# A change to a kernel

A Trainium2 kernel in raw Bass. Each change is traced through the code before it is run; then its result is given, and at the end why.

## The inputs

From the reference program:

~~~python
D_MODEL = 1024
BATCH = 1
SEQ = 256
DEPTH = 2
DEC_BATCH = 8
DEC_SEQ = 1
PAST_LEN = 2048
PAGE_SIZE = 128
HEAD_DIM = 64
MIX_WIDTH = D_MODEL
X_HEADS = 4
X_WIDTH = X_HEADS * HEAD_DIM
TOK_WIDTH = MIX_WIDTH - X_WIDTH
N_MEM = 256
M_HEADS = 8
M_HEAD_DIM = TOK_WIDTH // M_HEADS
CONV_W = 4
MLSTM_CHUNK = 64
N_Q = TOK_WIDTH // HEAD_DIM
N_KV = 4
GROUP = N_Q // N_KV
KV_WIDTH = N_KV * HEAD_DIM
CMP_STRIDE = 16
CMP_LEN = 2 * CMP_STRIDE
SLC_BLOCK = 64
N_SEL = 16
WINDOW = 512
Q_BLOCK = 128
D_FF = 2816
N_EXPERTS = 8
TOP_K = 2
E_FF = 7 * D_MODEL // 4
N_A = (DEPTH + 1) // 2
N_B = DEPTH // 2
A_IN = 4 * TOK_WIDTH + 2 * M_HEADS + X_WIDTH
B_IN = TOK_WIDTH + 6 * KV_WIDTH + 3 * N_Q + X_WIDTH
RMS_EPS = 1e-6
NEG = -1e30
BIG = 1e9
kernel_name = 'hybrid_mlstm_nsa_memory_decoder_step'
~~~

The reference program's inputs, by name, type and shape:

~~~text
x_prompt: float32 [1, 256, 1024]
x_sample: float32 [8, 1, 1024]
cache_mem_k: float32 [2, 8, 256, 4, 64]
cache_mem_v: float32 [2, 8, 256, 4, 64]
state_mlstm_C: float32 [1, 8, 8, 96, 96]
state_mlstm_n: float32 [1, 8, 8, 96]
state_mlstm_m: float32 [1, 8, 8]
state_mlstm_conv: float32 [1, 8, 3, 1536]
cache_nsa: float32 [1, 160, 128, 4, 4, 64]
cache_nsa_win: float32 [1, 8, 512, 2, 4, 64]
page_table: int32 [8, 16]
mem_prompt: float32 [1, 256, 1024]
norm_mix: float32 [2, 1024]
norm_mem: float32 [2, 1024]
norm_ffn: float32 [2, 1024]
norm_final: float32 [1024]
w_mem_kv: float32 [2, 1024, 512]
w_in_a: float32 [1, 1024, 3344]
b_gate_a: float32 [1, 16]
conv_a: float32 [1, 4, 1536]
head_norm_a: float32 [1, 768]
w_in_b: float32 [1, 1024, 2596]
b_gate_b: float32 [1, 36]
w_cmp1: float32 [1, 2, 2048, 64]
w_cmp2: float32 [1, 2, 64, 64]
pe_cmp: float32 [1, 2, 32, 64]
w_out: float32 [2, 1024, 1024]
w_ffn_gu: float32 [1, 1024, 5632]
w_ffn_d: float32 [1, 2816, 1024]
w_router: float32 [1, 1024, 8]
w_moe_gu: float32 [1, 8, 1024, 3584]
w_moe_d: float32 [1, 8, 1792, 1024]
~~~

## The kernel

This version passes the check below. Parts that the changes do not touch are left out, as marked.

~~~python
from contextlib import ExitStack
import numpy as np
import concourse.bass as bass
from concourse import mybir
F32 = mybir.dt.float32
F32R = mybir.dt.float32r
I32 = mybir.dt.int32
ALU = mybir.AluOpType
ACT = mybir.ActivationFunctionType
AX = mybir.AxisListType
P = 128
D = 1024
KT = D // P
TP, TS = 256, 8
NT = TP + TS
HD = 64
MH, MD = 8, 96
TOK = MH * MD
NQ, NKV, GRP = 12, 4, 3
NMEM = 256
XH = 4
CW = 4
DFF, EFF, NE = 2816, 1792, 8
PAGE, NPAGES, NPOOL = 128, 16, 160
PAST = PAGE * NPAGES
WBUF = 512
CST = 16
NSEG = PAST // CST
NCMP = NSEG - 1
NBLK = PAST // 64
NSEL = 16
EPS = 1e-6
FAR = 1e30
SLOPES = [float(np.float32(2.0) ** np.float32(-8.0 * (h + 1) / NQ)) for h in range(NQ)]
RING = 3
SLOT = 4096
SHARED = {
# ... lines 38 to 60 stand in the diff
for _sem, _stages in SHARED.items():
# ... lines 62 to 80 left out
assert UNITS % USLOTS == 0 and UNITS % UHIGH == 0 and GUJ * GUC == EFF and 4 * GUK == KT
PROMPT = {stage: {28 + 4 * n + first: n for n in range(2 * NQ)} for stage, first in (
# ... lines 83 to 88 stand in the diff
    def add(name, a):
        a = np.asarray(a, np.float32).reshape(P, -1)
        CONSTS[name] = (sum(c.shape[1] for c in cols), a.shape[1])
# ... lines 92 to 94 left out
    sel = np.zeros((P, 8, P))
    for e in range(8):
        sel[e, e] = 1
# ... lines 98 to 134 left out
def bc(ap, axis, n):
    v = ap.unsqueeze(axis)
    shape = list(v.shape)
    shape[axis] = n
    return v.broadcast_to(tuple(shape))
# ... lines 140 to 180 left out
def build(nc, I, O):
    ctx = ExitStack()
    with ctx:
        def sb(name, shape, dt=F32):
            return ctx.enter_context(nc.sbuf_tensor(name, shape, dt))
# ... lines 186 to 191 left out
        def S(name):
            name = STAGE.get(name, (name,))[0]
            if name not in sems:
                sems[name] = ctx.enter_context(nc.semaphore(name))
            return sems[name]
        def done(name, n=1):
            sem, before = STAGE.get(name, (name, 0))
            return S(sem), before + n
        bank = [ctx.enter_context(nc.psum_tensor(f"bank{i}", [P, 512], F32)) for i in range(8)]
# ... lines 201 to 208 stand in the diff
        def C(name):
# ... lines 210 to 214 left out
        tri, grp, nsl = C("tri"), C("grp"), C("nsl")
        hsel, nsl4 = C("hsel"), C("nsl4")
        lower = C("lower")
        xT = sb("xT", [P, KT, NT])
        uT, uT_r = sb_split("uT", [P, KT, NT])
        rstd = sb("rstd", [P, NT])
        rtmp = sb("rtmp", [P, NT])
# ... lines 222 to 230 stand in the diff
        arena, arena_r = sb_split("arena", [P, nfree])
        top = [0]
        def area(*shape, base=arena):
            n = int(np.prod(shape[1:]))
            a = top[0]
            top[0] += n
            assert top[0] <= nfree, (top[0], nfree)
            v = base[0:shape[0], a:a + n]
            if len(shape) > 2:
                names = "abcd"[:len(shape) - 1]
                v = v.rearrange(f"p ({' '.join(names)}) -> p {' '.join(names)}",
                                **{x: s for x, s in zip(names[:-1], shape[1:-1])})
            return v
        def place():
            return top[0]
# ... lines 246 to 251 left out
        top[0] = 0
        sq = area(P, KT, NT)
        kept = place()
        top[0] = 0
# ... lines 256 to 279 left out
        top[0] = a_work
# ... lines 281 to 294 left out
        top[0] = late
# ... lines 296 to 303 left out
        top[0] = late
        mvs_a = area(P, TS, 2, 256)
        assert place() <= a_work
        top[0] = a_work
        mem_u_a = area(P, KT, NMEM)
        top[0] = a_work
# ... lines 310 to 314 left out
        top[0] = c_place
# ... lines 316 to 318 left out
        top[0] = kept
# ... lines 320 to 324 left out
        top[0] = 0
        ub = area(P, 2, KT, P, base=arena_r)
        top[0] = kept
# ... lines 328 to 332 left out
        top[0] = xslot_at
# ... lines 334 to 343 left out
        top[0] = 0
# ... lines 345 to 368 left out
        def unit_slot(c, base=ring, extra=xslot):
# ... lines 370 to 380 left out
        top[0] = kept
        mixT = area(P, 6, NT)
        kvS = area(TS, 6, 256)
        g12 = area(NQ, 3, TS)
        page_row = area(1, TS * NPAGES).bitcast(I32)
        q12 = area(P, TS, NKV, NQ)[HD:P]
        qblk = area(P, TS, 2, 32)
        sel4 = area(P, TS, 8)
        oc = area(P, TS, 2, 6)
# ... lines 390 to 403 left out
        top[0] = b_work
# ... lines 405 to 413 left out
        top[0] = b_work
# ... lines 415 to 417 left out
        cmpt = area(P, 2, 2, NQ, 16)
# ... lines 419 to 454 stand in the diff
        oP = sq.rearrange("p k n -> p (k n)")[:, 0:2 * TOK].rearrange("p (i c) -> p i c", i=2)
        memf, mkvf = memT.rearrange("p k n -> p (k n)"), mkv.rearrange("p k n -> p (k n)")
        dsel = memf[:, 0:512 + P]
        d12b = mkvf[0:NQ, 0:NSEG]
        top[0] = slc0
# ... lines 460 to 493 left out
            def link(ins, name=None, signal=True):
                if not signal:
                    return
                s = name or own
                counts[s] = counts.get(s, 0) + 1
                ins.then_inc(S(s), 1)
                eng.wait_ge(*done(s, counts[s]))
# ... lines 501 to 525 left out
        def by_gu(name, base=ring):
            s_, _ = ring_at.at[name]
            return base[:, s_, :].rearrange("p (k c) -> p k c", c=256)
        def by_dn(name, base=ring):
# ... lines 530 to 567 left out
        def mem_attend(pe, mm, tr, L, between=None):
# ... lines 569 to 636 left out
        def mem_attend_dve(dve, link, V, L):
# ... lines 638 to 668 left out
            mx, sm = small[0:XH, 64:72], small[0:XH, 72:80]
# ... lines 670 to 772 left out
        def memory_dve(dve, link, V):
# ... lines 774 to 780 left out
                    link(V.tensor_copy(xqz[r, :, h // 2, h], xq[r, h // 2, TP:NT]), "ms_q1" if h == XH - 1 else None)
# ... lines 782 to 785 left out
            def weigh(n):
# ... lines 787 to 797 left out
            def slot(t):
                mx, sm = small[:, 64:66], small[:, 66:68]
# ... lines 800 to 811 left out
                    link(V.tensor_tensor(pms, both, bc(mx, 2, NMEM), ALU.subtract), "ms_d1")
# ... lines 813 to 816 left out
                    link(V.tensor_tensor(pms, pms, bc(sm, 2, NMEM), ALU.mult), "ms_p1")
                if t == 14:
                    dve.wait_ge(*done("ms_pt1"))
                    link(V.tensor_copy(pmsT.rearrange("p a r m -> p (a r m)"), bank[3][:, :]), "ms_pte1")
# ... lines 821 to 825 left out
                    link(V.tensor_copy(mixm[r, h // 2, TP:NT], ov[r, :, 2 * (h // 2) + h % 2]), "mixm1" if h == XH - 1 else None)
# ... lines 827 to 848 left out
        def layer_b_pe(pe, mm, tr, got, norm):
# ... lines 850 to 910 left out
            def branch(s):
# ... lines 912 to 918 left out
                if s == BRANCH["scores"]:
# ... lines 920 to 925 left out
                    m.then_inc(S("pc_s0"), 1)
                if s == BRANCH["turn"]:
                    pe.wait_ge(*done("pc_w"))
# ... lines 929 to 931 left out
                    m.then_inc(S("pc_t"), 1)
                if s == BRANCH["out"]:
                    pe.wait_ge(*done("pc_te"))
# ... lines 935 to 937 left out
                    m.then_inc(S("pc_o"), 1)
            def scores(n):
# ... lines 940 to 944 left out
                else:
                    pe.wait_ge(*done("pc_oe"))
# ... lines 947 to 957 left out
            def values(n):
# ... lines 959 to 961 left out
                if n:
                    pe.wait_ge(S("p_oe"), n)
# ... lines 964 to 967 left out
# ... lines 968 to 973 stand in the diff
# ... lines 974 to 978 left out
            pe.wait_ge(S("p_oe"), 2 * NQ)
            compress_values(pe, mm, TS)
            for j in range(6):
# ... lines 982 to 985 left out
                m.then_inc(S("om_mm"), 1)
# ... lines 987 to 1006 stand in the diff
# ... lines 1007 to 1038 left out
            def vals(b):
# ... lines 1040 to 1045 stand in the diff
                           past_rows(b, c)[:, r, 256:512], r == 0, r == 3)
                for r in range(4):
# ... lines 1048 to 1057 stand in the diff
                    for n in range(6):
                        turn(10 * b + 10 + n)
                turn_weights_s(b)
                if b + 1 < TS:
                    for n in range(6, 10):
# ... lines 1063 to 1079 stand in the diff
                for br in range(2):
# ... lines 1081 to 1085 left out
            m.then_inc(S("cm_o"), 1)
            pe.wait_ge(*done("mixT"))
# ... lines 1088 to 1105 left out
            for n in range(6):
                i, half = n // 2, n % 2
# ... lines 1108 to 1110 left out
                m.then_inc(S("ur_mm"), 1)
            pe.wait_ge(*done("rank"))
# ... lines 1113 to 1142 left out
            def block_of(e, more):
                pe.wait_ge(S("m_ul"), e + 1)
                for c in range(4 * GUJ):
                    half, u, part = c // 8, c // 4 % 2, c % 4
# ... lines 1147 to 1205 left out
        STEPS = 16 * TS
# ... lines 1207 to 1232 left out
        def multiply_prompt(pe, mm):
            for kd in range(2):
                for part in range(2):
                    pe.wait_ge(S(f"xe{part}"), 2 * kd + 2)
                for i in range(8):
                    m = mm(acc(0, kd)[:, 0:64], pair(kd, i), xt0[:, kd, 64 * i:64 * i + 64], i == 0, i == 7)
                m.then_inc(S("cm"), 1)
        def compress_pe(pe, mm, tr, beside):
            def turn(t):
# ... lines 1242 to 1245 left out
                for part in range(2):
                    pe.wait_ge(S(f"xe{part}"), 4 + t - 1)
# ... lines 1248 to 1251 left out
            def mul(t):
                c, h, kd = phase(t)
                if t % 4 == 0:
                    for part in range(2):
                        pe.wait_ge(S(f"xe{part}"), 4 + t + 4)
# ... lines 1257 to 1261 left out
                m.then_inc(S("cm"), 1)
            turn(0)
            for t in range(STEPS + LATE):
# ... lines 1265 to 1272 left out
                    compress_values(pe, mm, c)
# ... lines 1274 to 1284 stand in the diff
            pe.wait_ge(S("kce"), c + 1)
            for r in range(1 if c else GRP):
                for g in range(NKV):
                    m = mm(bank[7][32 * r:32 * r + nv, HD * g:HD * g + HD], hs[:, 1, nv * g:nv * g + nv], w2[:, 1, :])
            m.then_inc(S("vv2"), 1)
        def compress_scores(pe, mm, c):
            b = c - 1
            pe.wait_ge(S("kve"), c + 1)
            if c == 1:
                pe.wait_ge(*done("q12"))
# ... lines 1295 to 1297 left out
            m.then_inc(S("cs_mm"), 1)
        def compress_add(dve, link, V, c, kd):
# ... lines 1300 to 1303 left out
                dve.wait_ge(S("vv2"), c)
# ... lines 1305 to 1310 stand in the diff
                for r in range(2):
                    link(V.tensor_copy(*piece0(n, 1, r)), "xe1", r == 1)
        def compress_dve(dve, link, V, beside):
            for t in range(STEPS + LATE):
                if t < STEPS:
                    dve.wait_ge(S("ct"), 4 + t + 1)
                    if t >= 8 and t % 4 == 0:
                        dve.wait_ge(S("cm"), 2 + t - 8)
# ... lines 1319 to 1331 left out
        def compress_keys_dve(dve, link, V, c):
# ... lines 1333 to 1338 left out
            else:
                if c >= 3:
                    dve.wait_ge(S("cs_mm"), c - 2)
# ... lines 1342 to 1351 left out
        def compress_scores_dve(dve, link, V, c):
            dve.wait_ge(S("cs_mm"), c)
# ... lines 1354 to 1387 left out
        def layer_b_dve(dve, link, V, norm):
# ... lines 1389 to 1397 left out
            link(V.tensor_tensor(g12, bank[4][0:NQ, 0:3 * TS].rearrange("p (c b) -> p c b", c=3), bc(gb12, 2, TS), ALU.add), "bg_ev")
# ... lines 1399 to 1426 left out
            link(V.tensor_copy(qrow[:, 512:TOK], bank[7][0:TS, 0:TOK - 512]), "qr_ev")
# ... lines 1428 to 1438 left out
            def branch(s):
# ... lines 1440 to 1455 left out
                    link(V.tensor_tensor(w, w, bc(mp, 3, 15), ALU.subtract), "pc_d0")
                if s == BRANCH["weigh"]:
                    dve.wait_ge(*done("gates", 3))
                    dve.wait_ge(*done("pc_e0"))
# ... lines 1460 to 1464 left out
                    link(V.tensor_tensor(w, w, bc(lp, 3, 15), ALU.mult), "pc_w")
                if s == BRANCH["out_ev"]:
                    o5 = oP.rearrange("p i (g r d) -> p i g r d", g=NKV, r=GRP)
                    dve.wait_ge(*done("pc_o"))
# ... lines 1469 to 1475 left out
                link(V.tensor_copy(qblk[64 * (g % 2):64 * (g % 2) + 64, :, g // 2, h], src), "q12" if h == NQ - 1 else None)
# ... lines 1477 to 1485 left out
            def weigh(n):
# ... lines 1487 to 1491 left out
            def out(n):
# ... lines 1493 to 1496 left out
                for br in range(2):
                    link(V.scalar_tensor_tensor(o, bank[4][:, HD * br:HD * br + HD], small[:, b0 + 2 + br:b0 + 3 + br], o,
# ... lines 1499 to 1504 stand in the diff
                    score(PROMPT["score"][s])
                if s in PROMPT["weigh"]:
                    weigh(PROMPT["weigh"][s])
# ... lines 1508 to 1513 left out
            for j in range(6):
                dve.wait_ge(*done("om_mm", j + 1))
# ... lines 1516 to 1550 stand in the diff
                if b >= 2:
# ... lines 1552 to 1557 left out
                link(V.tensor_tensor(v, v, bc(sel4[:, b, :], 2, 64), ALU.add))
                link(V.tensor_reduce(mneg4[:, 0, b:b + 1], s_[:, 0:512], AX.X, ALU.max, negate=True))
# ... lines 1560 to 1565 stand in the diff
                    dve.wait_ge(S("pv_mm"), b - 1)
                link(V.tensor_copy(pT4[:, b % 2, 0:512], bank[6][:, :]), signal=False)
                link(V.tensor_copy(pT4[:, b % 2, 512:512 + P], bank[4 + b % 2][:, P:2 * P]), "pt_ev")
# ... lines 1569 to 1575 stand in the diff
            link(V.tensor_reduce(m8, mall.rearrange("p (r c h) -> p r h c", r=2, c=4), AX.X, ALU.min))
            link(V.tensor_tensor(m8[:, :, 0:NQ], m8[:, :, 0:NQ], new_s, ALU.min))
            link(V.tensor_tensor(past8, bc(m8, 2, 4), mall.rearrange("p (r c h) -> p r c h", r=2, c=4), ALU.subtract))
            link(V.tensor_tensor(new8, m8[:, :, 0:NQ], new_s, ALU.subtract), "cm_d")
# ... lines 1580 to 1587 left out
            link(V.tensor_tensor(new8, new8, f8[:, :, 0:NQ], ALU.mult))
# ... lines 1589 to 1594 stand in the diff
            dve.wait_ge(*done("cm_o"))
# ... lines 1596 to 1602 left out
            def low_part(c, e):
# ... lines 1604 to 1608 left out
                V.tensor_tensor(unit_low(c), unit_slot(c), unit_high(c), ALU.subtract).then_inc(S("m_sp"), 1)
# ... lines 1610 to 1621 left out
            L_, E_ = lg[:, :, 0, :], lg[:, :, 1, :]
# ... lines 1623 to 1625 left out
            other, own = bc(L_, 2, NE), bc(L_, 3, NE)
# ... lines 1627 to 1632 left out
            link(V.tensor_scalar(chosen, l8, 2.0, None, ALU.is_lt), "rank")
# ... lines 1634 to 1636 left out
            link(V.tensor_tensor(E_, L_, bc(ws1, 2, NE), ALU.subtract), "rt_d")
# ... lines 1638 to 1662 left out
            link(V.tensor_scalar(yidx, slots, -1.0, None, ALU.add), "y_at")
# ... lines 1664 to 1730 left out
        def layer_b_act(act, link, f, root):
            root(3, NT)
            act.wait_ge(*done("bg_ev"))
# ... lines 1734 to 1738 left out
            def branch(s):
# ... lines 1740 to 1744 left out
                if s == BRANCH["expo"]:
                    act.wait_ge(*done("pc_d0"))
                    link(f(scp[:, :, :, 0:15], scp[:, :, :, 0:15], ACT.Exp), "pc_e0")
                if s == BRANCH["turned"]:
                    act.wait_ge(*done("pc_t"))
# ... lines 1750 to 1752 left out
            def expo(n):
# ... lines 1754 to 1760 left out
            def turned(n):
# ... lines 1762 to 1765 left out
                link(f(pT[:, n % 2, :, :].rearrange("p (a t) n -> p a (t n)", a=2)[:, :, 0:nk],
# ... lines 1767 to 1780 stand in the diff
                    link(f(s4[:, b % 2, a:z], s4[:, b % 2, a:z], ACT.Exp, bias=mneg4[:, r, b:b + 1], accum_out=sum4[:, r, b:b + 1]),
                         "s_e" if r else None)
            for n in range(10 * TS):
# ... lines 1784 to 1789 stand in the diff
            act.wait_ge(*done("cm_d"))
            link(f(ex8, ex8, ACT.Exp), "cm_e")
# ... lines 1792 to 1796 left out
            act.wait_ge(S("pv_mm"), TS)
# ... lines 1798 to 1800 left out
            act.wait_ge(*done("ur_0"))
            for n in range(6):
                i, cols = n // 2, slice(512 * (n % 2), 512 * (n % 2) + 512)
                b_ = bank[(4, 5, 0, 1, 6, 7)[n]]
                act.wait_ge(*done("ur_mm", n + 1))
                link(f(urow[:, 0, i, cols] if i < 2 else urow2[0:TS, cols], b_[0:(P if i < 2 else TS), :], ACT.Copy), "ur_hi")
            act.wait_ge(*done("rt_d"))
# ... lines 1808 to 1866 left out
        def layer_b_pool(pool, load, store):
# ... lines 1868 to 1891 left out
            pool.wait_ge(*done("mixm1"))
            load("ld_cmpt", cmpt.rearrange("p a i h n -> p (a i h n)"), I["cmp_prompt"])
# ... lines 1894 to 1902 stand in the diff
                window(b)
            pool.wait_ge(*done("wob_ev", KT))
            load("ld_wr", wr, I["w_router"][0].rearrange("(k p) e -> p k e", p=P))
            pool.wait_ge(*done("y_at"))
            def low_pooled(e):
                for c in POOLED:
                    pool.wait_ge(S("m_hi"), e * UNITS + c + 1)
                    nc.gpsimd.tensor_tensor(unit_low(c), unit_slot(c), unit_high(c), ALU.subtract).then_inc(S("m_sq"), 1)
            for e in range(BLOCKS - 1):
# ... lines 1912 to 1914 left out
                nc.gpsimd.tensor_scalar(slots, slots, -float(P), None, ALU.add).then_inc(S("oh_p"), 1)
                pool.wait_ge(S("oh_p"), e * 7 + 1)
                for r in range(2):
                    for i in range(3):
                        nc.gpsimd.tensor_scalar(eq[:, r, i, :], C("count"), slots[:, r, i:i + 1], None, ALU.is_equal).then_inc(S("oh_p"), 1)
# ... lines 1920 to 1930 left out
        def page_numbers(b):
            _, numbers = nc.values_load_multi_w_load_instructions(
                page_row[0:1, NPAGES * b:NPAGES * b + NPAGES], engines=(mybir.EngineType.SP,), min_val=0, max_val=NPOOL - 1,
                skip_runtime_bounds_check_because="the reference indexes its pool with the same table")
# ... lines 1935 to 1944 stand in the diff
                    half, u, part = c // 8, c // 4 % 2, c % 4
                    a = EFF * u + 2 * GUC * half
                    src = I["w_moe_gu"][0, e].rearrange("(k p) c -> p k c", p=P)[:, GUK * part:GUK * part + GUK, a:a + 2 * GUC]
                else:
                    first, n = DOWN0[c - 4 * GUJ], DOWNK[c - 4 * GUJ]
                    src = I["w_moe_d"][0, e].rearrange("(k p) c -> p k c", p=P)[:, first:first + n, :]
                sp.dma_start(unit_slot(c), src).then_inc(S(f"mw{s}"), 16)
# ... lines 1952 to 1959 stand in the diff
                load(c, 0)
            sp.wait_ge(*done("wob_ev", KT))
            sp.dma_start(gain_row, I["norm_final"].rearrange("(o d) -> o d", o=1).broadcast_to((P, D))).then_inc(S("ld_gain"), 16)
            sp.dma_start(scr_y[0:1, 0:16], y_e[0:1, 0:16]).then_inc(S("m_st"), 16)
            which = list(range(NE))
            for b in range(BLOCKS):
                for c in range(USLOTS, UNITS):
                    sp.wait_ge(*done("m_pe", b * UNITS + c - USLOTS + 1))
                    load(c, which[b])
                    if b and c == 10:
                        store_y(b - 1)
                if b == NE - 1:
                    sp.wait_ge(*done("m_ex"))
                    for i in range(BLOCKS - NE):
                        which.append(nc.values_load(ex4i[0:1, i:i + 1], engines=(mybir.EngineType.SP,), min_val=0, max_val=NE - 1,
                                                    skip_runtime_bounds_check_because="a count of experts, cut to the last one"))
                if b + 1 < BLOCKS:
                    for c in range(USLOTS):
                        sp.wait_ge(*done("m_pe", b * UNITS + UNITS - USLOTS + c + 1))
                        load(c, which[b + 1])
            store_y(BLOCKS - 1)
            for i in range(2):
                sp.wait_ge(*done(f"f_y{i}"))
                sp.dma_start(O["y_prompt"][0, P * i:P * i + P], y_o[:, i, :]).then_inc(S("st_y"), 16)
            sp.wait_ge(*done("f_y2"))
            sp.dma_start(O["y_sample"][:, 0], y_o[0:TS, 2, :]).then_inc(S("st_y"), 16)
            sp.wait_ge(S("st_y"), 48)
        @block.sync
        def _(sp):
# ... lines 1989 to 1997 left out
            def load(n):
                name, _, dmas = chunks[n]
                s, _ = ring_at.at[name]
                if n >= RING:
                    sem, value = chunks[n - RING][1]
                    sp.wait_ge(*done(sem, value))
                for off, parts, dims, src in dmas:
# ... lines 2005 to 2012 stand in the diff
            sp.wait_ge(*done("bkv_mm", 9))
            for b in range(TS):
                numbers = page_numbers(b)
                for half in range(2):
                    if b:
# ... lines 2018 to 2023 stand in the diff
                for l in range(8 * half, 8 * half + 8):
                    sp.dma_start(past_row(0, l), page_rows(numbers[l], 1)).then_inc(S("ld_g0"), 16)
# ... lines 2026 to 2051 stand in the diff
                s, loaded = ring_at.at[name]
                pe.wait_ge(S(f"w_in{s}"), loaded)
                return slot_view(name)
            def mm(out, lhsT, rhs, first=True, last=True, **kw_):
                return nc.tensor.matmul(out, lhsT, rhs, start=first, stop=last, **kw_)
            def tr(out, in_, n):
                return nc.tensor.transpose(out, in_, ident[0:n, 0:n])
# ... lines 2059 to 2197 left out
            for n in range(2 * MH):
                h, half = n // 2, n % 2
# ... lines 2200 to 2260 left out
        def _(dve):
# ... lines 2262 to 2362 left out
            def weigh(h):
# ... lines 2364 to 2480 left out
            def f(out, in_, fn, **kw_):
                return nc.scalar.activation(out, in_, fn, **kw_)
# ... lines 2483 to 2539 left out
        def _(pool):
            def load(name, dst, src, **kw_):
                pool.dma_start(dst, src, **kw_).then_inc(S(name), 16)
# ... lines 2543 to 2597 left out
    arrays, I, O = {}, {}, {}
# ... lines 2599 to 2604 left out
        I[name] = nc.dram_tensor(f"in_{name}", a.shape, mybir.dt.from_np(a.dtype), kind="ExternalInput").ap()
# ... lines 2606 to 2610 left out
~~~

## The check

Each version is built for the chip and then run in the instruction-level simulator with its race detector on. The run must end, and the outputs must be finite and agree with the reference within bounds. A version can fail by a data race, a semaphore race, a deadlock, NaN or inf, wrong values, a read of memory that it has not written, or a refusal by the build. The simulator fills memory that was never written with NaN and refuses most reads of bytes that still belong to an earlier tile.

## Change 1, to the kernel above

~~~diff
--- before.py
+++ after.py
@@ -38,23 +38,23 @@
     "proj_mm": (("g_mm", 3), ("qk_mm", 16), ("v_mm", 6), ("o_mm", 8), ("woa_mm", 8),
                 ("bg_mm", 3), ("bq_mm", 6), ("bkv_mm", 9), ("wob_mm", 8)),
     "turn_mm": (("set_mm", 17), ("cvh_mm", 1), ("cvo_mm", 4), ("bT_mm", 1), ("qks_mm", 1), ("ms_pt0", 1),
-                ("ms_pt1", 1), ("kd_mm", 8), ("kn_mm", 2), ("om_mm", 6), ("pct", 1), ("ur_mm", 6), ("xr_mm", 3)),
+                ("ms_pt1", 1), ("kd_mm", 8), ("kn_mm", 2), ("om_mm", 6), ("ur_mm", 6), ("xr_mm", 3)),
     "once_mm": (("mkT_mm0", 1), ("gb_mm", 1), ("hn_mm", 1), ("hn_bc", 8), ("ms_o0", 1), ("mkT_mm1", 1), ("ms_o1", 1), ("qr_mm", 1),
-                ("pc_s0", 1), ("pc_t", 1), ("pc_o", 1), ("im", 1), ("oc_mm", 1), ("cm_t", 1), ("cm_b", 1), ("cm_o", 1),
+                ("pc_s0", 1), ("pc_t", 1), ("pc_o", 1), ("im", 2), ("pct", 1), ("cm_t", 1), ("oc_mm", 1), ("cm_b", 1), ("cm_o", 1),
                 ("rt", 1), ("cum", 1)),
     "proj_ev": (("woa_ev", 8), ("bq_ev", 6), ("bkv_ev", 9), ("wob_ev", 8)),
     "turn_ev": (("set_ev", 17), ("cvo_ev", 4), ("kd_ev", 8), ("kn_ev", 2), ("om_ev", 6), ("ur_lo", 6)),
     "once_dve": tuple((n, 1) for n in (
         "pre0", "mt_s", "bd0", "qk_done", "n_s", "bd", "hsq", "ms_q0", "ms_d0", "ms_p0", "ms_pte0", "mixm0", "u_split0",
-        "bg_ev", "ms_q1", "ms_d1", "ms_p1", "ms_pte1", "mixm1", "qr_ev", "pc_d0", "q12", "pc_w", "pc_oe", "pc_d",
-        "pc_p", "pc_s", "imp", "pct_ev", "sel", "oc_ev", "pz0", "cm_d", "cm_f", "cm_g", "mixT", "ur_0", "rank", "rt_d", "y_at",
+        "bg_ev", "ms_q1", "ms_d1", "ms_p1", "ms_pte1", "mixm1", "qr_ev", "pc_d0", "q12", "pc_w", "pc_oe", "pz0", "pc_d", "pc_p", "imp", "sel", "pc_d1", "pc_p1", "imp1", "sel1",
+        "pct_ev", "cm_d", "cm_f", "oc_ev", "cm_g", "mixT", "ur_0", "rank", "rt_d", "y_at",
         "m_ex", "f_acc0", "f_acc1", "f_rc0", "f_y0", "f_rc1", "f_y1", "f_acc2", "f_rc2", "f_y2")),
     "copied": (("qk_ev", 16), ("v_ev", 6), ("o_ev", 8)),
     "unit_mm": (("ff_mm", 30), ("m_pe", 288)),
     "parts": (("ff_sp", 30), ("m_sp", 288)),
     "hidden": (("ff_h", 22), ("m_h", 48)),
     "gated": (("ff_si", 22), ("m_si", 48)),
-    "once_act": (("ms_e0", 1), ("gates", 3), ("ms_e1", 1), ("pc_e0", 1), ("pc_te", 1), ("pc_e", 1),
+    "once_act": (("ms_e0", 1), ("gates", 3), ("ms_e1", 1), ("pc_e0", 1), ("pc_te", 1), ("pc_e", 2),
                  ("cm_e", 1), ("rt_e", 1), ("f_ss0", 1), ("f_ss1", 1), ("f_rs0", 1), ("f_rs1", 1), ("f_ss2", 1), ("f_rs2", 1)),
 }
 STAGE = {}
@@ -83,6 +83,7 @@
     ("scores", 1), ("score", 3), ("expo", 5), ("turn", 6), ("weigh", 7), ("turned", 8), ("values", 9), ("out", 11))}
 BRANCH = {"mul": 2, "second": 4, "add": 5, "gelu": 6, "keys": 8, "keys_ev": 9, "values": 11, "values_ev": 12, "scores": 14,
           "less": 16, "expo": 18, "weigh": 20, "turn": 22, "turned": 24, "out": 26, "out_ev": 28}
+HALF = {"less": 83, "expo": 85, "weigh": 87, "sum": 88, "sum_ev": 89, "rank": (104, 107, 110, 113, 116, 119)}
 CONSTS = {}
 def _const_arrays():
     cols = []
@@ -201,8 +202,8 @@
         chunks = chunk_list(I)
         ring_at = Ring(chunks)
         by_name = {name: dmas for name, _, dmas in chunks}
-        scr_imp = nc.dram_tensor("scr_imp", (NKV, TS * 33), F32).ap()
-        scr_sel = nc.dram_tensor("scr_sel", (4, NKV, TS * 8), F32).ap()
+        scr_imp = nc.dram_tensor("scr_imp", (2, NKV, TS // 2 * 33), F32).ap()
+        scr_sel = nc.dram_tensor("scr_sel", (2, 4, NKV, TS // 2 * 8), F32).ap()
         scr_y = nc.dram_tensor("scr_y", (BLOCKS * P, D), F32).ap()
         ncst = I["consts"].shape[1]
         consts = sb("consts_sb", [P, ncst])
@@ -222,9 +223,10 @@
         gain = sb("gain", [P, 56])
         memT = sb("memT", [P, KT, NMEM])
         ring, ring_r = sb_split("ring", [P, RING, SLOT])
-        mkv = sb("mkv", [P, 2, 512])
-        mkT = sb("mkT", [P, 2, NMEM])
-        xq = sb("xq", [P, 2, NT])
+        mem_all = sb("mem_all", [P, 2 * 512 + 2 * NMEM + 2 * NT])
+        mkv = mem_all[:, 0:1024].rearrange("p (k n) -> p k n", k=2)
+        mkT = mem_all[:, 1024:1536].rearrange("p (k n) -> p k n", k=2)
+        xq = mem_all[:, 1536:1536 + 2 * NT].rearrange("p (k n) -> p k n", k=2)
         mixm = sb("mixm", [P, 2, NT])
         small = sb("small", [P, 512])
         nfree = nc.sbuf_bytes_remaining // 4 - 64
@@ -419,36 +421,30 @@
         assert place() <= slc0 + CST * 512
         top[0] = slc0 + CST * 512
         x_place = place()
-        xts = (ring[:, 1, SLOT // 2:SLOT], uT.rearrange("p k n -> p (k n)")[:, 0:SLOT // 2], area(P, SLOT // 2))
+        xts = (None, uT.rearrange("p k n -> p (k n)")[:, 0:SLOT // 2], area(P, SLOT // 2))
         xt0 = xts[2][:, 0:1024].rearrange("p (k n) -> p k n", k=2)
         hb = area(HD, 2, 512)
         hs = area(P, 2, 512)
         hs, kc = hs[0:HD], hs[HD:P]
         cmp_end = place()
-        v_place = place()
-        vcmp = area(P, TS, 256)
-        imp = area(NKV, TS, 33)
-        imp32 = area(32, 33)
-        sel32 = area(32, 33)
-        pc_place = place()
-        pc = area(NQ, TS, NSEG)
-        pcT = area(P, TS, NQ)
-        psum4 = uT.rearrange("p k n -> p (k n)")[0:NKV, 0:TS * NSEG].rearrange("p (b n) -> p b n", b=TS)
+        xts = (area(P, SLOT // 2),) + xts[1:]
         kv_place = max(place(), mem_end)
-        top[0] = v_place
-        qrow = area(TS, TOK)
-        qprod = area(TS, TOK)
-        assert place() <= v_place + TS * 256
-        top[0] = v_place
-        pcT3 = area(96, 8, P)
-        assert place() <= v_place + TS * 256
-        top[0] = pc_place
-        scp = area(P, 2, NQ, 32)
-        assert place() <= pc_place + TS * NSEG
-        top[0] = x_place
-        rank = area(32, 33, 33)
-        rank2 = area(32, 33, 33)
-        assert top[0] <= cmp_end
+        vcmp = ring[:, 1, 0:2048].rearrange("p (b d) -> p b d", b=TS)
+        pcT3 = ring[0:96, 1, 0:1024].rearrange("p (a q) -> p a q", a=8)
+        top[0] = SLOT + SLOT // 2
+        flat_ring = ring.rearrange("p s c -> p (s c)")
+        pc = area(NQ, TS, NSEG, base=flat_ring)
+        pcT = area(P, TS, NQ, base=flat_ring)
+        imp = area(NKV, TS, 33, base=flat_ring)
+        imp32 = area(16, 33, base=flat_ring)
+        sel32 = area(16, 33, base=flat_ring)
+        psum4 = area(NKV, TS // 2, NSEG, base=flat_ring)
+        assert place() <= 2 * SLOT
+        scp = flat_ring[:, SLOT + SLOT // 2:SLOT + SLOT // 2 + 768].rearrange("p (i h n) -> p i h n", i=2, h=NQ)
+        rank = memT.rearrange("p k n -> p (k n)")[0:16, 640:640 + 33 * 33].rearrange("p (a b) -> p a b", a=33)
+        rank2 = mem_all[0:16, 512:512 + 33 * 33].rearrange("p (a b) -> p a b", a=33)
+        qrow = memT.rearrange("p k n -> p (k n)")[0:TS, 640:640 + TOK]
+        qprod = sq.rearrange("p k n -> p (k n)")[0:TS, 1024:1024 + TOK]
         top[0] = kv_place
         kvP = area(P, 2, 6, 256)
         kdup = area(P, 2, NKV, TP)
@@ -968,6 +964,8 @@
                 m.then_inc(S("p_o"), 1)
             def prompt(s):
                 branch(s)
+                if s == HALF["sum"]:
+                    sum_groups(pe, mm, 0)
                 if s in PROMPT["scores"]:
                     scores(PROMPT["scores"][s])
                 if s in PROMPT["turn"]:
@@ -987,20 +985,17 @@
                 if j == 1:
                     compress_scores(pe, mm, TS)
             pe.wait_ge(*done("om_ev", 6))
-            pe.wait_ge(*done("pc_p"))
-            for i in range(2):
-                m = mm(bank[i][0:NKV, 0:4 * NCMP], grp[0:NQ, :], pc[:, 4 * i:4 * i + 4, 0:NCMP])
-            m.then_inc(S("im"), 1)
-            pe.wait_ge(*done("pc_s"))
-            for b in range(TS):
-                m = tr(bank[2][0:NCMP, NQ * b:NQ * b + NQ], pc[:, b, 0:NCMP], NQ)
-            m.then_inc(S("pct"), 1)
-            pe.wait_ge(*done("pct_ev"))
-            for b in range(TS):
-                for j in range(2):
-                    m = mm(bank[3][:, NQ * b + 6 * j:NQ * b + 6 * j + 6], vcmp[0:NCMP, b, P * j:P * j + P],
-                           pcT[0:NCMP, b, 6 * j:6 * j + 6])
-            m.then_inc(S("oc_mm"), 1)
+            def compressed_turn():
+                for b in range(TS):
+                    m = tr(bank[2][0:NCMP, NQ * b:NQ * b + NQ], pc[:, b, 0:NCMP], NQ)
+                m.then_inc(S("pct"), 1)
+            def compressed_values():
+                pe.wait_ge(*done("pct_ev"))
+                for b in range(TS):
+                    for j in range(2):
+                        m = mm(bank[3][:, NQ * b + 6 * j:NQ * b + 6 * j + 6], vcmp[0:NCMP, b, P * j:P * j + P],
+                               pcT[0:NCMP, b, 6 * j:6 * j + 6])
+                m.then_inc(S("oc_mm"), 1)
             def turn(n):
                 b, c, j, keys = key_rows(n)
                 if n % 10 == 0:
@@ -1040,6 +1035,8 @@
                 pe.wait_ge(S("pt_ev"), b + 1)
                 if b:
                     pe.wait_ge(S("o_s"), b)
+                else:
+                    pe.wait_ge(*done("imp1"))
                 for r in range(4):
                     for c in range(4):
                         mm(bank[7][32 * c:32 * c + 32, 0:256], pT4[:, b % 2, P * r + 32 * c:P * r + 32 * c + 32],
@@ -1048,10 +1045,9 @@
                     m = mm(bank[7][32 * r:32 * r + 32, 256:512], pT4[:, b % 2, 512 + 32 * r:512 + 32 * r + 32],
                            winb[b % 2][:, r, 256:512])
                 m.then_inc(S("pv_mm"), 1)
-            pe.wait_ge(*done("oc_ev"))
             for n in range(10):
                 turn(n)
-            pe.wait_ge(*done("pz0"))
+            sum_groups(pe, mm, 1)
             scores_s(0)
             for b in range(TS):
                 if b + 1 < TS:
@@ -1063,17 +1059,20 @@
                         turn(10 * b + 10 + n)
                     vals(b)
                     scores_s(b + 1)
+            compressed_turn()
             pe.wait_ge(S("kt_e"), 10 * TS)
             for br in range(2):
                 tr(bank[0][0:TS, P * br:P * br + P], mneg4[:, br, :], P)
                 m = tr(bank[0][0:TS, 256 + P * br:256 + P * br + P], sum4[:, br, :], P)
             m.then_inc(S("cm_t"), 1)
             vals(TS - 1)
+            compressed_values()
             pe.wait_ge(*done("cm_f"))
             for br in range(2):
                 m = tr(bank[1][:, TS * br:TS * br + TS], ex8[:, P * br:P * br + P], TS)
             m.then_inc(S("cm_b"), 1)
             pe.wait_ge(*done("cm_g"))
+            pe.wait_ge(*done("oc_ev"))
             pe.wait_ge(S("o_s"), TS)
             for j in range(2):
                 o = bank[2 + j][:, 0:6 * TS]
@@ -1274,11 +1273,16 @@
                 if c >= 2 and n == 0:
                     compress_scores(pe, mm, c - 1)
                 beside(t)
+        def sum_groups(pe, mm, half):
+            pe.wait_ge(*done(("pc_p", "pc_p1")[half]))
+            mm(bank[7][0:NKV, 0:4 * NCMP], grp[0:NQ, :], pc[:, 4 * half:4 * half + 4, 0:NCMP]).then_inc(S("im"), 1)
         def compress_keys(pe, mm, c):
             nv = segments(c) - 1
             pe.wait_ge(S("ge"), c + 1)
             if c >= 2:
                 pe.wait_ge(S("cse"), c - 1)
+            if c == 5:
+                pe.wait_ge(*done("imp"))
             mm(bank[7][0:HD, 0:NKV * nv], w2[:, 0, :], hs[:, 0, 0:NKV * nv]).then_inc(S("kv2"), 1)
         def compress_values(pe, mm, c):
             nv = segments(c) - 1
@@ -1305,6 +1309,42 @@
             o = hs[:, kd, 0:NKV * nv].rearrange("p (g n) -> p g n", g=NKV)
             link(V.tensor_tensor(o, acc(c, kd)[0:HD, 0:W].rearrange("p (g n) -> p g n", g=NKV)[:, :, 0:nv],
                                  hb[:, kd, 0:W].rearrange("p (g n) -> p g n", g=NKV)[:, :, 1:ns], ALU.add), "hs")
+        def pool_less(dve, link, V, half):
+            mx, p_ = small[0:NQ, 160 + 4 * half:164 + 4 * half], pc[:, 4 * half:4 * half + 4, 0:NCMP]
+            link(V.tensor_reduce(mx, p_, AX.X, ALU.max))
+            link(V.tensor_tensor(p_, p_, bc(mx, 2, NCMP), ALU.subtract), ("pc_d", "pc_d1")[half])
+        def pool_weigh(dve, link, V, half):
+            mx, p_ = small[0:NQ, 160 + 4 * half:164 + 4 * half], pc[:, 4 * half:4 * half + 4, 0:NCMP]
+            dve.wait_ge(*done("pc_e", half + 1))
+            link(V.tensor_reduce(mx, p_, AX.X, ALU.add))
+            link(V.reciprocal(mx, mx))
+            link(V.tensor_tensor(p_, p_, bc(mx, 2, NCMP), ALU.mult), ("pc_p", "pc_p1")[half])
+        def pool_sum(dve, link, V, half):
+            p_ = pc[:, 4 * half:4 * half + 4, 0:NCMP]
+            all_ = imp[:, 4 * half:4 * half + 4, :]
+            mid = all_[:, :, 1:31]
+            dve.wait_ge(*done("im", half + 1))
+            link(V.tensor_copy(psum4[:, :, 0:NCMP], bank[7][0:NKV, 0:4 * NCMP].rearrange("p (b n) -> p b n", b=4)))
+            link(V.memset(all_, 1e9))
+            link(V.tensor_reduce(mid, psum4[:, :, 3:123].rearrange("p b (j w) -> p b j w", w=4), AX.X, ALU.add))
+            link(V.tensor_tensor(mid, mid, psum4[:, :, 7:127].rearrange("p b (j w) -> p b j w", w=4)[:, :, :, 0], ALU.add),
+                 ("imp", "imp1")[half])
+            link(V.tensor_tensor(p_, p_, bc(g12[:, 0, 4 * half:4 * half + 4], 2, NCMP), ALU.mult))
+        def pool_rank(dve, link, V, half, part):
+            other, own = bc(imp32, 1, 33), bc(imp32, 2, 33)
+            if part == 0:
+                dve.wait_ge(S("ld_imp"), 16 * half + 16)
+                link(V.tensor_tensor(rank, other, own, ALU.is_gt))
+            if part == 1:
+                link(V.tensor_tensor(rank2, other, own, ALU.is_equal))
+            if part == 2:
+                link(V.tensor_tensor(rank2, rank2, lower[0:16, :].rearrange("p (a b) -> p a b", a=33), ALU.mult))
+            if part == 3:
+                link(V.tensor_tensor(rank, rank, rank2, ALU.add))
+            if part == 4:
+                link(V.tensor_reduce(sel32, rank, AX.X, ALU.add))
+            if part == 5:
+                link(V.tensor_scalar(sel32, sel32, float(NSEL), -FAR, ALU.is_ge, ALU.mult), ("sel", "sel1")[half])
         def compress_prompt_dve(dve, link, V):
             for n in range(4):
                 dve.wait_ge(S("ct"), n + 1)
@@ -1499,6 +1539,16 @@
                                                 ALU.mult, ALU.add), "p_oe" if br else None)
             def prompt(s):
                 branch(s)
+                if s == HALF["less"] - 1:
+                    link(V.memset(sel4, 0.0), "pz0")
+                if s == HALF["less"]:
+                    pool_less(dve, link, V, 0)
+                if s == HALF["weigh"]:
+                    pool_weigh(dve, link, V, 0)
+                if s == HALF["sum_ev"]:
+                    pool_sum(dve, link, V, 0)
+                if s in HALF["rank"]:
+                    pool_rank(dve, link, V, 0, HALF["rank"].index(s))
                 if 8 <= s < 8 + NQ:
                     spread_queries(s - 8)
                 if s in PROMPT["score"]:
@@ -1516,35 +1566,9 @@
                 link(V.tensor_copy(mixT[:, j, 0:TP], bank[j % 2][:, 0:TP]), "om_ev")
                 if j == 1:
                     compress_scores_dve(dve, link, V, TS)
-            mx, p_ = small[0:NQ, 160:168], pc[:, :, 0:NCMP]
-            link(V.tensor_reduce(mx, p_, AX.X, ALU.max))
-            link(V.tensor_tensor(p_, p_, bc(mx, 2, NCMP), ALU.subtract), "pc_d")
-            dve.wait_ge(*done("pc_e"))
-            link(V.tensor_reduce(mx, p_, AX.X, ALU.add))
-            link(V.reciprocal(mx, mx))
-            link(V.tensor_tensor(p_, p_, bc(mx, 2, NCMP), ALU.mult), "pc_p")
-            dve.wait_ge(*done("im"))
-            link(V.tensor_tensor(p_, p_, bc(g12[:, 0, :], 2, NCMP), ALU.mult), "pc_s")
-            for i in range(2):
-                link(V.tensor_copy(psum4[:, 4 * i:4 * i + 4, 0:NCMP],
-                                   bank[i][0:NKV, 0:4 * NCMP].rearrange("p (b n) -> p b n", b=4)))
-            link(V.memset(imp, 1e9))
-            mid = imp[:, :, 1:31]
-            link(V.tensor_reduce(mid, psum4[:, :, 3:123].rearrange("p b (j w) -> p b j w", w=4), AX.X, ALU.add))
-            link(V.tensor_tensor(mid, mid, psum4[:, :, 7:127].rearrange("p b (j w) -> p b j w", w=4)[:, :, :, 0], ALU.add), "imp")
-            dve.wait_ge(*done("pct"))
-            link(V.tensor_copy(pcT[0:NCMP, :, :].rearrange("p b h -> p (b h)"), bank[2][0:NCMP, 0:TS * NQ]), "pct_ev")
-            dve.wait_ge(S("ld_imp"), 16)
-            other, own = bc(imp32, 1, 33), bc(imp32, 2, 33)
-            link(V.tensor_tensor(rank, other, own, ALU.is_gt))
-            link(V.tensor_tensor(rank2, other, own, ALU.is_equal))
-            link(V.tensor_tensor(rank2, rank2, lower[0:32, :].rearrange("p (a b) -> p a b", a=33), ALU.mult))
-            link(V.tensor_tensor(rank, rank, rank2, ALU.add))
-            link(V.tensor_reduce(sel32, rank, AX.X, ALU.add))
-            link(V.tensor_scalar(sel32, sel32, float(NSEL), -FAR, ALU.is_ge, ALU.mult), "sel")
-            dve.wait_ge(*done("oc_mm"))
-            link(V.tensor_copy(oc.rearrange("p b j c -> p (b j c)"), bank[3][:, 0:TS * NQ]), "oc_ev")
-            link(V.memset(sel4, 0.0), "pz0")
+            pool_less(dve, link, V, 1)
+            pool_weigh(dve, link, V, 1)
+            pool_sum(dve, link, V, 1)
             def softmax_s(b):
                 s_ = s4[:, b % 2, :]
                 dve.wait_ge(S("s_s"), b + 1)
@@ -1560,6 +1584,8 @@
                 link(V.tensor_reduce(mneg4[:, 1, b:b + 1], s_[:, 512:512 + P], AX.X, ALU.max, negate=True), "s_mx")
             dve.wait_ge(S("ld_sel"), 64)
             softmax_s(0)
+            for part in range(3):
+                pool_rank(dve, link, V, 1, part)
             for b in range(TS):
                 dve.wait_ge(S("pt_mm"), b + 1)
                 if b >= 2:
@@ -1569,7 +1595,14 @@
                 if b + 1 < TS:
                     dve.wait_ge(S("pv_mm"), b + 1)
                     link(V.tensor_copy(o4[b], bank[7][:, :]), "o_s")
+                    if b == 3:
+                        dve.wait_ge(S("ld_sel"), 128)
                     softmax_s(b + 1)
+                if b == 0:
+                    for part in range(3, 6):
+                        pool_rank(dve, link, V, 1, part)
+            dve.wait_ge(*done("pct"))
+            link(V.tensor_copy(pcT[0:NCMP, :, :].rearrange("p b h -> p (b h)"), bank[2][0:NCMP, 0:TS * NQ]), "pct_ev")
             dve.wait_ge(*done("cm_t"))
             mall, lall = (bank[0][0:TS, a:a + 256] for a in (0, 256))
             past8, new8 = ex8[:, 0:256].rearrange("p (r c h) -> p r c h", r=2, c=4), ex8[:, 256:280].rearrange("p (r h) -> p r h", r=2)
@@ -1589,6 +1622,8 @@
             link(V.tensor_tensor(fnew, bc(new8, 2, TS), bc(bc(ident[0:TS, 0:TS], 1, 2), 3, NQ), ALU.mult), "cm_f")
             dve.wait_ge(S("pv_mm"), TS)
             link(V.tensor_copy(o4[TS - 1], bank[7][:, :]), "o_s")
+            dve.wait_ge(*done("oc_mm"))
+            link(V.tensor_copy(oc.rearrange("p b j c -> p (b j c)"), bank[3][:, 0:TS * NQ]), "oc_ev")
             dve.wait_ge(*done("cm_b"))
             link(V.tensor_tensor(fmat, bc(bc(hsel, 1, TS), 1, 2),
                                  bc(bank[1][:, 0:2 * TS].rearrange("p (r b) -> p r b", r=2), 3, NQ), ALU.mult), "cm_g")
@@ -1767,14 +1802,15 @@
                        bank[6][:, :].rearrange("p (a k) -> p a k", a=2)[:, :, 0:nk], ACT.Copy), "p_te")
             def prompt(s):
                 branch(s)
+                if s == HALF["expo"]:
+                    act.wait_ge(*done("pc_d"))
+                    link(f(pc[:, 0:4, 0:NCMP], pc[:, 0:4, 0:NCMP], ACT.Exp), "pc_e")
                 if s in PROMPT["expo"]:
                     expo(PROMPT["expo"][s])
                 if s in PROMPT["turned"]:
                     turned(PROMPT["turned"][s])
             compress_act(act, link, f, prompt)
             compress_gelu(act, link, f, TS)
-            act.wait_ge(*done("pc_d"))
-            link(f(pc[:, :, 0:NCMP], pc[:, :, 0:NCMP], ACT.Exp), "pc_e")
             def weights(b):
                 act.wait_ge(S("s_mx"), b + 1)
                 for r, (a, z) in enumerate(((0, 512), (512, 512 + P))):
@@ -1784,6 +1820,9 @@
                 b, c, j, keys = key_rows(n)
                 act.wait_ge(S("kt_t"), n + 1)
                 link(f(keys, bank[n % 2][:, :].rearrange("p (r n) -> p r n", r=4), ACT.Copy), "kt_e")
+                if n == 5:
+                    act.wait_ge(*done("pc_d1"))
+                    link(f(pc[:, 4:8, 0:NCMP], pc[:, 4:8, 0:NCMP], ACT.Exp), "pc_e")
                 if b and n % 10 == 3:
                     weights(b - 1)
             weights(TS - 1)
@@ -1894,9 +1933,10 @@
             load("ld_d12", d12b, I["dist12"])
             def window(b):
                 load(f"ld_win{b % 2}", winb[b % 2], I["cache_nsa_win"][0, b].rearrange("(p r) k g d -> p r (k g d)", r=4))
-            pool.wait_ge(*done("oc_ev"))
+            pool.wait_ge(S("p_oe"), 2 * NQ)
             pool.wait_ge(S("st_win"), 64)
             window(0)
+            pool.wait_ge(S("cm"), 2 + STEPS)
             window(1)
             for b in range(2, TS):
                 pool.wait_ge(S("pv_mm"), b - 1)
@@ -1935,10 +1975,24 @@
             return numbers
         def page_rows(number, kinds):
             return I["cache_nsa"][0, number].rearrange("r k g d -> r (k g d)")[:, 512 * kinds:512 * kinds + 512]
+        def pass_sums(sp, half):
+            sp.wait_ge(*done(("imp", "imp1")[half]))
+            sp.dma_start(scr_imp[half].rearrange("g (b j) -> g b j", b=4), imp[:, 4 * half:4 * half + 4, :]).then_inc(S("st_imp"), 16)
+            sp.wait_ge(S("st_imp"), 16 * half + 16)
+            sp.dma_start(imp32, scr_imp[half].rearrange("g (b j) -> (g b) j", b=4)).then_inc(S("ld_imp"), 16)
+        def pass_choice(sp, half):
+            sp.wait_ge(*done(("sel", "sel1")[half]))
+            sp.dma_start(scr_sel[half].rearrange("c g (b j) -> (g b) c j", b=4),
+                         sel32[:, 0:NBLK].rearrange("p (c j) -> p c j", c=4)).then_inc(S("st_sel"), 16)
+            sp.wait_ge(S("st_sel"), 16 * half + 16)
+            sp.wait_ge(*done("pz0"))
+            for c in range(4):
+                sp.dma_start(sel4[32 * c:32 * c + NQ, 4 * half:4 * half + 4, :].rearrange("p b j -> p (b j)"),
+                             bc(scr_sel[half, c], 1, GRP)).then_inc(S("ld_sel"), 16)
         def past(sp, b):
             for l, number in enumerate(page_numbers(b)):
                 sp.dma_start(past_row(b, l), page_rows(number, 1)).then_inc(S(f"ld_g{b % 3}"), 16)
-        def moe_load(sp):
+        def moe_load(sp, load_last):
             def load(c, e):
                 s = c % USLOTS
                 if c < 4 * GUJ:
@@ -1952,8 +2006,9 @@
             def store_y(b):
                 sp.wait_ge(S("m_y"), b + 2)
                 sp.dma_start(scr_y[P * b:P * b + P, :], y_e).then_inc(S("m_st"), 16)
-            sp.wait_ge(S("pv_mm"), TS - 2)
             for c in range(USLOTS):
+                if c == 2:
+                    load_last()
                 if c in (2, 4, 6):
                     sem, value = chunks[len(chunks) - 3 + (c - 2) // 2][1]
                     sp.wait_ge(*done(sem, value))
@@ -2005,8 +2060,8 @@
                     k = int(np.prod(dims))
                     sp.dma_start(ring[0:parts, s, off:off + k].rearrange("p (k c) -> p k c", k=dims[0]), src)\
                       .then_inc(S(f"w_in{s}"), 16)
-            first_late = len(chunks) - 3
-            assert first_late % RING == 2
+            first_late = len(chunks) - 4
+            assert first_late % RING == 1
             for n in range(first_late):
                 load(n)
             sp.wait_ge(S("ld_pt"), 16)
@@ -2018,6 +2073,9 @@
                         sp.wait_ge(S("ct"), 4 + 16 * (b - 1) + 8 * half + 8)
                     for l in range(8):
                         sp.dma_start(gat[:, half, l, :], page_rows(numbers[8 * half + l], 0)).then_inc(S(f"ld_c{half}"), 16)
+                    if b == 6 and half == 0:
+                        pass_sums(sp, 0)
+            pass_choice(sp, 0)
             numbers = page_numbers(0)
             for half in range(2):
                 sp.wait_ge(S("ct"), 4 + 16 * (TS - 1) + 8 * half + 8)
@@ -2026,26 +2084,19 @@
             sp.wait_ge(S("vv2"), TS + 1)
             sp.wait_ge(S("p_oe"), 2 * NQ)
             past(sp, 1)
-            sp.wait_ge(*done("imp"))
-            sp.dma_start(scr_imp, imp.rearrange("p b j -> p (b j)")).then_inc(S("st_imp"), 16)
-            sp.wait_ge(S("st_imp"), 16)
-            sp.dma_start(imp32, scr_imp.rearrange("g (b j) -> (g b) j", b=TS)).then_inc(S("ld_imp"), 16)
-            sp.wait_ge(*done("sel"))
-            sp.dma_start(scr_sel.rearrange("c g (b j) -> (g b) c j", b=TS),
-                         sel32[:, 0:NBLK].rearrange("p (c j) -> p c j", c=4)).then_inc(S("st_sel"), 16)
-            sp.wait_ge(S("st_sel"), 16)
-            sp.wait_ge(*done("pz0"))
-            for c in range(4):
-                sp.dma_start(sel4[32 * c:32 * c + NQ, :, :].rearrange("p b j -> p (b j)"),
-                             bc(scr_sel[c], 1, GRP)).then_inc(S("ld_sel"), 16)
+            pass_sums(sp, 1)
+            sp.wait_ge(S("cs_mm"), TS)
             past(sp, 2)
+            pass_choice(sp, 1)
             for b in range(2, TS - 1):
                 sp.wait_ge(S("pv_mm"), b - 1)
                 past(sp, b + 1)
             sp.wait_ge(S("pv_mm"), TS - 1)
-            for n in range(first_late, len(chunks)):
-                load(n)
-            moe_load(sp)
+            load(first_late + 1)
+            load(first_late + 2)
+            sp.wait_ge(*done("oc_mm"))
+            load(first_late)
+            moe_load(sp, lambda: load(first_late + 3))
         @block.tensor
         def _(pe):
             def got(name):
~~~

### Trace

1. Inventory, in diff order.
   - Stage tables: `pct` moves from `turn_mm` to `once_mm`; `im` and `pc_e` become 2; new `once_dve` names `pc_d1`, `pc_p1`, `imp1`, `sel1`; `pc_s` is gone; `pz0` and `oc_ev` move.
   - `HALF` adds steps 83 to 119. `scr_imp` and `scr_sel` gain a half axis.
   - `mem_all` holds mkv, mkT and xq.
   - vcmp, pcT3, pc, pcT, imp, imp32, sel32, psum4 and scp move to ring slot 1; rank and qrow to memT; rank2 to `mem_all`; qprod to sq; `xts[0]` to the arena.
   - PE: `sum_groups` into bank 7; `compressed_turn` (bank 2) and `compressed_values` (bank 3) go late.
   - DVE: `pool_*` helpers. ACT: two exponentials. Pool: new window waits.
   - SP: `pass_sums`, `pass_choice`, `first_late = len(chunks) - 4`, `load_last`.

2. Do stage offsets match issue order?
   - PE issues pc_o (step 26), im (88), im (after turn 9), pct, cm_t, oc_mm, cm_b, cm_o. The list reads `("im", 2), ("pct", 1), ("cm_t", 1), ("oc_mm", 1), ("cm_b", 1)`.
   - DVE issues pc_oe (28), pz0 (82), pc_d (83), pc_p (87), imp (89), sel (119), pc_d1, pc_p1, imp1, sel1 (inside b=0), pct_ev, cm_d, cm_f, oc_ev, cm_g. The list agrees.
   - ACT issues pc_te, pc_e (85), pc_e (n=5), cm_e. No wait has a wrong value.

3. Space in slot 1.
   - Start is 6144. pc takes 8·128=1024, pcT 96, imp 264, imp32 33, sel32 33, psum4 4·128=512, in all 1962. The end is 8106, under the asserted 8192.
   - The low half holds vcmp, 2048 columns, exactly to 6144.
   - The arena loses 3498 columns and gains 2048. `mem_all` has the size of the three old tensors. Space is not the failure.

4. Is a weight chunk still in slot 1?
   - The old assertion `first_late % RING == 2` with len-3 gives len%3=2, so chunk len-4 sits in slot 1. It used to be loaded early; `range(first_late)` now stops before it.
   - Chunk len-7 was in slot 1 earlier. Old `xts[0]` overwrote that slot's high half from compression step 0. The new low-half users start later, with pcT3 at step 24; the consumer of len-7 stands in left-out lines.
   - At the end, `sp.wait_ge(*done("oc_mm"))` precedes `load(first_late)`, so the last reads of vcmp and pcT have completed. pc was read by the pct transposes, before oc_mm.
   - `load(first_late + 3)` also uses slot 1 and waits for chunk first_late's consumer through `chunks[n - RING]`.

5. Aliases.
   - rank covers memT 640..1728, with `dsel` at 0..639. qrow uses 640..1407 early. memT has 2048 columns.
   - rank2 covers `mem_all` 512..1600, crossing mkv, mkT and the start of xq. d12b uses only 0..127. The layer-B memory attention ends at mixm1, before step 104.
   - qprod in sq 1024..1791 crosses oP at 0..1535. oP is first written by out_ev (28) or the prompt outputs; qprod's use is in left-out lines, and its old neighbour qrow is written at qr_ev, before pc_d0. No printed conflict.
   - scp shares 6144..6911 with pc, as it shared pc's start before.

6. Bank 7, first half.
   - PE at 88 waits pc_p, then writes `bank[7][0:NKV, 0:4 * NCMP]`, 508 columns. DVE at 89 waits im 1 and copies.
   - Can `compress_keys(5)` overwrite it? `if c == 5: pe.wait_ge(*done("imp"))` stops that. Could this wait stand before step 88 and deadlock? mul(79) needs xe 4+79's group, and keys follow mul by several steps; the call step itself is left out. With sample 4 ending at t=79 plus the pipeline delay, about 90 is plausible.
   - Are values(4) out of bank 7 before 88? `compress_values_dve` takes them on DVE ahead of keys(5). Its exact step is left out; pc_p at 87 orders everything earlier on DVE.

7. Bank 7, second half. PE runs turns 0..9, then waits pc_p1. ACT's second exp stands after eviction n=5 and waits pc_d1, which DVE gives right after the om loop; turns 8 and 9 then proceed. `vals(0)` waits imp1 before writing bank 7. No cycle.

8. The gate multiply comes after the imp1 increment. Does `compressed_turn` read pc too early? PE has by then waited `pt_ev` values that DVE raises later in its order, and each DVE link waits for its own completion. That covers both halves.

9. Banks 2 and 3 late. Turning sample 7's weights needs its softmax, so DVE has already read the sample score banks. `pct_ev` guards pcT, and `oc_ev` is waited before `bank[2 + j]` is rewritten.

10. SP round trip.
   - b=6 half 0 waits ct 4+80+8=92, loads, then waits imp (DVE step 89). DVE step 104 waits ld_imp 16. Turn 104 needs half 1 of b=6, issued after `pass_sums(0)`, which needs nothing later than 89.
   - `sel` is at 119, the last step of b=7's half 0, already loaded. `pass_choice(0)` follows b=7's second-half load.
   - Shapes: [4,4,33] to (4,132), back as [16,33]; [16,4,8] to (4,4,32), then 4·3 rows by 32 into sel4.

11. Counter reuse. Could half 1 meet the wait `ld_sel` 64? Its DMAs need sel1, which DVE gives only after that wait. 128 is waited at b=3, before `softmax_s(4)`. sel32 is rewritten only after 64, so its outgoing DMA has landed, in line with the Trainium skill on DMA: only the full semaphore count means all data landed. imp32 is reloaded after sel, and rank part 0 waits ld_imp 32. past(3) comes behind `pass_choice(1)`, and b=0 on PE and DVE needs only past(1).

12. Removed waits. Window 0 no longer waits for oc_ev but for all p_oe; window 1 waits cm 130, the last read of the xts buffers. past(2) waits cs_mm 8. The placement of winb and past_row is left out. The new waits name the readers that could still be there. moe_load's pv_mm TS-2 is covered by TS-1 and oc_mm. `small` 160..167 is now written at 83 and 87, between prompt softmaxes; the prompt's own columns are partly left out, so an overlap would be silent wrong values.

13. Weighing. Nothing printed fails. The riskiest new access is `sum_groups` half 0 in bank 7, closed by the c==5 wait on imp and by DVE order before pc_p. Remaining doubt lies in left-out steps and placements. The forecast is that the version passes.

Verdict before the run: it passes the check (chance of passing: 73 in 100).

### Result

The version passed the check.

## Why change 1 passed

A near version failed with a data race:

~~~text
RaceCondition: Single-core race (core 0)
READ(ring) without proper synchronization with prior op WRITE(ring) that updates w_in1 to 304, but this READ only waited on w_in1 >= 288. The prior op is SDMA packets on HWDGE queue of SP (qSPDynamicHW) engines 0,1,2,3,4,5,6,7,8,9,10,11,12,13,14,15 (#335 on engine 0).
Prior Instruction I-2273 :  SP DMACopy wait:S[proj_mm]>=53 out=[dt.float32@ring_set+4096:[[12288, 128], [256, 8], [1, 256]]] in=[dt.float32@in_w_out_set+1048576:[[1024, 128], [131072, 8], [1, 256]]] queue=qSPDynamicHW mode=Copy oob_is_err=True cce_op=AluOpType.bypass single_packet=False ant_dge_precooked=True  update:S[w_in1]+=16
[cut]
~~~

From that version to this one:

~~~diff
--- before.py
+++ after.py
@@ -1993,5 +1993,5 @@
             for l, number in enumerate(page_numbers(b)):
                 sp.dma_start(past_row(b, l), page_rows(number, 1)).then_inc(S(f"ld_g{b % 3}"), 16)
-        def moe_load(sp):
+        def moe_load(sp, load_last):
             def load(c, e):
                 s = c % USLOTS
@@ -2007,6 +2007,7 @@
                 sp.wait_ge(S("m_y"), b + 2)
                 sp.dma_start(scr_y[P * b:P * b + P, :], y_e).then_inc(S("m_st"), 16)
-            sp.wait_ge(S("pv_mm"), TS - 2)
             for c in range(USLOTS):
+                if c == 2:
+                    load_last()
                 if c in (2, 4, 6):
                     sem, value = chunks[len(chunks) - 3 + (c - 2) // 2][1]
@@ -2092,7 +2093,9 @@
                 past(sp, b + 1)
             sp.wait_ge(S("pv_mm"), TS - 1)
-            for n in range(first_late, len(chunks)):
-                load(n)
-            moe_load(sp)
+            load(first_late + 1)
+            load(first_late + 2)
+            sp.wait_ge(*done("oc_mm"))
+            load(first_late)
+            moe_load(sp, lambda: load(first_late + 3))
         @block.tensor
         def _(pe):
~~~

Ring slot 1 now holds `vcmp`, `pcT`, `pc` and the importance buffers, while `compressed_turn()` and `compressed_values()` run after the sample loop. Chunk `first_late` has index `len(chunks) - 4`, and `assert first_late % RING == 1` places it in that slot. Its own ring wait names only the weight chunk three before it. What protects the slot's new contents is SP's `sp.wait_ge(*done("oc_mm"))` before `load(first_late)`: PE raises oc_mm on the last matmul that reads `vcmp` and `pcT`, after the pct transposes have read `pc`.

The near version ran `for n in range(first_late, len(chunks))` after only `pv_mm` TS - 1. The message shows that load: it writes `ring_set+4096`, which is slot 1, and waits for proj_mm 53. That is 3+16+6+8+8+3+6 = 50, plus 3 of bkv_mm. The racing read had seen `w_in1` 288, not 304. The message does not name the reader, but the write covers 8 · 256 = 2048 columns from 4096, exactly the columns of `vcmp`, while the pct transposes read `pc` from 6144 on. The reader is therefore likely an oc_mm matmul, and those are issued after the `vals(b)` that brings pv_mm to 7.

`load(first_late + 3)`, also in slot 1, still follows `load(first_late)`, and now runs inside `moe_load` through `load_last`. The rule, that a wait must cover the slot's last reader, comes from the code and the message.

On a chip. No chip run of this version is shown, and a pass in the simulator leaves that open.

The trace in hindsight. The forecast was right. Step 4 decided it: it placed the late chunk in slot 1 and named the oc_mm wait that the near version lacks, though step 13 ranked bank 7 as riskier.

Step 12 is false: "`small` 160..167 is now written at 83 and 87". Half 0 uses `160 + 4 * half:164 + 4 * half`, so those steps write 160..163. Columns 164..167 are written by half 1, after the prompt steps.

Step 6's "about 90 is plausible", step 4's "pcT3 at step 24", the use of qprod in step 5 and the placements in step 12 rest on left-out lines or guesses. The pass settles, for the simulator, that the `c == 5` wait does not deadlock and that the `small` columns give no wrong values beyond the bounds.

To carry over. When scratch data moves into a weight ring slot and its readers move later, find by index which late chunk lands in that slot. Check that its load waits for the last scratch reader, since the ring's own wait covers only the previous chunk's consumer.
